# A change to a kernel

A Trainium2 kernel in Tile for eight cores. Each change is traced through the code before it is run; then its result is given, and at the end why.

## The inputs

From the reference program:

~~~python
D_MODEL = 1024
BATCH = 1
SEQ = 1024
DEPTH = 1
HEAD_DIM = 64
DA_HEADS = 8
DA_V_DIM = 2 * HEAD_DIM
NSA_HEADS = 16
NSA_GROUPS = 2
NSA_HPG = NSA_HEADS // NSA_GROUPS
CMP_BLOCK = 32
CMP_STRIDE = 16
CMP_HIDDEN = 256
SLC_BLOCK = 64
SLC_TOPN = 16
WIN = 512
Q_BLOCK = 128
SLC_Q_BLOCK = 64
D_FF = 2816
ROPE_THETA = 10000.0
EPS = 1e-6
NEG_INF = -1e30
FORCE_SCORE = 1e9
DA_QK_W = DA_HEADS * 2 * HEAD_DIM
DA_V_W = DA_HEADS * DA_V_DIM
NSA_Q_W = NSA_HEADS * HEAD_DIM
NSA_KV_W = NSA_GROUPS * HEAD_DIM
NSA_GATE_W = 3 * NSA_HEADS
IN_WIDTHS = (DA_QK_W, DA_QK_W, DA_V_W, NSA_Q_W) + (NSA_KV_W,) * 6 + (NSA_GATE_W, D_MODEL, D_MODEL)
D_IN = sum(IN_WIDTHS)
kernel_name = 'hybrid_diffattn_nsa_macaron'
_drawn_inputs = setup_float32
def setup_float32(seed: int = 0) -> dict:
    key = jax.random.key(0)
    ks = jax.random.split(key, 24)
    f32 = jnp.float32
    def w(k, shape, fan_in):
        return jax.random.normal(k, shape, f32) * fan_in ** -0.5
    def gain(k, shape):
        return 1.0 + 0.05 * jax.random.normal(k, shape, f32)
    return {
        'x': jax.random.normal(ks[0], (BATCH, SEQ, D_MODEL), f32),
        'ffn1_norm': gain(ks[1], (DEPTH, D_MODEL)),
        'ffn1_w1': w(ks[2], (DEPTH, D_MODEL, D_FF), D_MODEL),
        'ffn1_w3': w(ks[3], (DEPTH, D_MODEL, D_FF), D_MODEL),
        'ffn1_w2': w(ks[4], (DEPTH, D_FF, D_MODEL), D_FF),
        'mix_norm': gain(ks[5], (DEPTH, D_MODEL)),
        'w_in': w(ks[6], (DEPTH, D_MODEL, D_IN), D_MODEL),
        'da_lambda': 0.1 * jax.random.normal(ks[7], (DEPTH, 4, HEAD_DIM), f32),
        'da_head_norm': gain(ks[8], (DEPTH, DA_HEADS, DA_V_DIM)),
        'cmp_pos': 0.1 * jax.random.normal(ks[9], (DEPTH, 2, CMP_BLOCK, HEAD_DIM), f32),
        'cmp_w1': w(ks[10], (DEPTH, 2, CMP_BLOCK * HEAD_DIM, CMP_HIDDEN), CMP_BLOCK * HEAD_DIM),
        'cmp_w2': w(ks[11], (DEPTH, 2, CMP_HIDDEN, HEAD_DIM), CMP_HIDDEN),
        'w_proj_da': w(ks[12], (DEPTH, DA_V_W, D_MODEL), DA_V_W),
        'w_proj_nsa': w(ks[13], (DEPTH, NSA_Q_W, D_MODEL), NSA_Q_W),
        'w_out': w(ks[14], (DEPTH, D_MODEL, D_MODEL), D_MODEL),
        'ffn2_norm': gain(ks[15], (DEPTH, D_MODEL)),
        'ffn2_w1': w(ks[16], (DEPTH, D_MODEL, D_FF), D_MODEL),
        'ffn2_w3': w(ks[17], (DEPTH, D_MODEL, D_FF), D_MODEL),
        'ffn2_w2': w(ks[18], (DEPTH, D_FF, D_MODEL), D_FF),
        'final_norm': gain(ks[19], (D_MODEL,)),
    }
def setup_float32(seed=0):
    import zlib
    import numpy as np
    out = dict(_drawn_inputs(seed))
    spreads = {}
    factors = {'da_head_norm': 3.021, 'cmp_pos': 3.813, 'ffn2_norm': 3.138}
    for name, (base, spread) in spreads.items():
        noise = np.random.default_rng([zlib.crc32(name.encode()), seed]).standard_normal(out[name].shape)
        drawn = base * np.exp(spread * noise) if base else spread * noise
        out[name] = __import__('jax').numpy.asarray(drawn.astype(out[name].dtype))
    for name, factor in factors.items():
        out[name] = (out[name] * factor).astype(out[name].dtype)
    return out
def setup_inputs():
    return {k: jnp.asarray(v).astype(jnp.bfloat16) for k, v in setup_float32(0).items()}
~~~

## The kernel

This version passes the check below. Parts that the changes do not touch are left out, as marked.

~~~python
import numpy as np
import ml_dtypes
from concourse import mybir
import concourse.bass as bass
from concourse import masks
from concourse.libnrt import PhysicalAddress, get_dma_mask_from_physical, logical_to_physical_core_id
from concourse.kernels.custom_comms.mesh import tile_mesh_alltoall_device, tile_mesh_allgather_device
AF = mybir.ActivationFunctionType
AX = mybir.AxisListType
OP = mybir.AluOpType
BF = mybir.dt.bfloat16
F32 = mybir.dt.float32
G = [list(range(8))]
EPS = 1e-6
LIMIT = int(np.float32(560.0).view(np.int32))
def input_shard_spec():
    return {
        "x": (None, ("core_a", "core_b"), None),
        "ffn1_w1": (None, None, "hbm"),
        "ffn1_w3": (None, None, "hbm"),
        "ffn1_w2": (None, "hbm", None),
        "ffn2_w1": (None, None, "hbm"),
        "ffn2_w3": (None, None, "hbm"),
        "ffn2_w2": (None, "hbm", None),
        "da_head_norm": (None, ("core_a", "core_b", "hbm"), None),
    }
def peer(arm, rank):
    lg = arm.logical - arm.logical % 8 + rank
    ph = logical_to_physical_core_id(lg % 128, arm.node_id_4 & 1, trn_type="TRN2")
    return ph, PhysicalAddress.from_phys(ph)
def rope_table():
    i = (np.arange(128) % 32).astype(np.float32)
    inv = (1.0 / (np.float32(10000.0) ** (i * 2.0 / 64.0))).astype(np.float32)
    ang = np.arange(1024, dtype=np.float32)[None, :] * inv[:, None]
    return np.stack([np.cos(ang), np.sin(ang)], axis=1).astype(ml_dtypes.bfloat16)
def kernel(tc, ins, outs):
    nc = tc.nc
    with tc.sbuf_pool(name="c", bufs=1) as cp, tc.sbuf_pool(name="w", bufs=15) as wp, \
            tc.sbuf_pool(name="t", bufs=2) as tp, tc.sbuf_pool(name="p", bufs=8) as ptp, \
            tc.psum_pool(name="big", bufs=2) as pbig, tc.psum_pool(name="o", bufs=2) as po, \
            tc.psum_pool(name="m", bufs=2) as pm:
        with tc.manual_schedule(engines={mybir.EngineType.PE, mybir.EngineType.Activation, mybir.EngineType.DVE}):
            body(tc, nc, ins, outs, cp, wp, tp, ptp, pbig, po, pm)
def body(tc, nc, ins, outs, cp, wp, tp, ptp, pbig, po, pm):
# ... lines 45 to 48 left out
    wz = cp.tile([128, 512], BF, name="wz")
    nc.vector.memset(wz[:], 0.0)
    warm = cp.tile([128, 2], F32, name="warm")
    nc.vector.memset(warm[:], 0.0)
    def keep_warm(n):
        ps = po.tile([128, 512], F32, name="o")
        for _ in range(n):
            nc.tensor.matmul(ps[:], lhsT=wz[:, 0:128], rhs=wz[:], start=True, stop=True)
    keep_warm(7)
    growr = cp.tile([128, 4096], BF, name="growr", tag="sdb")
    hgr = cp.tile([1, 128], BF, name="hgr")
    for i, nm in enumerate(("ffn1_norm", "mix_norm", "ffn2_norm")):
        nc.scalar.dma_start(out=growr[0:1, i * 1024:(i + 1) * 1024], in_=ins[nm][:, :])
    nc.scalar.dma_start(out=growr[0:1, 3072:4096], in_=ins["final_norm"][:].unsqueeze(0))
    nc.scalar.dma_start(out=hgr[:], in_=ins["da_head_norm"][0])
    xo = cp.tile([128, 1024], BF, name="xo", tag="xo")
    xt = cp.tile([128, 1024], BF, name="xt", tag="xt")
# ... lines 66 to 69 left out
    ident_t = cp.tile([128, 128], BF, name="ident")
    masks.make_identity(nc, ident_t[:])
    ident = ident_t[:]
    ones = cp.tile([1, 128], BF, name="ones")
    nc.gpsimd.memset(ones[:], 1.0)
    mhalf = cp.tile([128, 8], F32, name="mhalf")
    nc.gpsimd.memset(mhalf[:], -0.5)
    dmas = []
    def stream_dma(out, in_):
        d = nc.sync.dma_start(out=out, in_=in_)
        if len(dmas) >= 3:
            tc.add_manual_dep(d.ins, dmas[-3].ins.name, sdep, reason="keep the DMA queue short")
        dmas.append(d)
        return d
    gates_dma = {}
    def wload(shape, src):
        n = int(np.prod(shape))
        t = wp.tile([128, 2048], BF, name="w")
        v = t[:, 0:n]
        if len(shape) == 2:
            v = v.rearrange("p (a b) -> p a b", a=shape[0])
        stream_dma(v, src)
        return v
    def load_ffn(nm):
        w1 = ins[nm + "_w1"][0].rearrange("(n p) f -> p n f", p=128)
        w3 = ins[nm + "_w3"][0].rearrange("(n p) f -> p n f", p=128)
        w2 = ins[nm + "_w2"][0].rearrange("(n p) d -> p n d", p=128)
        l1 = []
        for c in range(0, 8, 2):
            a = wload([8, 256], w1[:, :, c * 128:(c + 2) * 128])
            b = wload([8, 256], w3[:, :, c * 128:(c + 2) * 128])
            for i in range(2):
                l1.append([[v[:, kd, i * 128:(i + 1) * 128] for kd in range(8)] for v in (a, b)])
        ab = []
        for w in (w1, w3):
            hv = [wload([4, 384], w[:, 4 * h:4 * h + 4, 1024:1408]) for h in range(2)]
            ab.append(hv)
        for i in range(3):
            l1.append([[hv[kd // 4][:, kd % 4, i * 128:(i + 1) * 128] for kd in range(8)] for hv in ab])
        l2 = []
        for c in range(0, 11, 2):
            m = min(2, 11 - c)
            a = wload([m, 1024], w2[:, c:c + m, :])
            for i in range(m):
                l2.append(a[:, i, :])
        return l1, l2
    grow = [cp.tile([128, 1024], BF, name=f"grow{i}") for i in range(4)]
    def gain_mm(i, n, out):
        nc.tensor.matmul(out, lhsT=ones[:], rhs=growr[0:1, i * 1024 + n * 512:i * 1024 + (n + 1) * 512], start=True, stop=True)
    for n in range(2):
        ps = pm.tile([128, 512], F32, name="m")
        gain_mm(0, n, ps[:])
        (nc.vector.tensor_copy if n else nc.scalar.copy)(grow[0][:, n * 512:(n + 1) * 512], ps[:])
    def v4(ap):
        return ap.rearrange("p (a b) -> p a b", a=4)
    class Norm:
        def __init__(self, g, w):
            self.g, self.w = g, w
            self.r = None
            self.ss = [tp.tile([128, 1], F32, name=f"ss{w}{n}") for n in range(1024 // w)]
            self.xg = [tp.tile([128, w], BF, name=f"xg{w}{n}", tag=f"xg{w}{n}", bufs=1 if w == 256 else 2) for n in range(1024 // w)]
        def square(self, n, src, dve=False):
            junk = tp.tile([128, 512], BF, name=f"junk{int(dve)}", bufs=1)[:, 0:self.w]
            if dve:
                nc.vector.scalar_tensor_tensor(out=junk, in0=src, scalar=1.0, in1=src, op0=OP.mult, op1=OP.mult, accum_out=self.ss[n][:])
            else:
                nc.scalar.activation(junk, src, AF.Square, accum_out=self.ss[n][:])
        def scale(self, n, src):
            nc.vector.tensor_tensor(self.xg[n][:], src, self.g[:, n * self.w:(n + 1) * self.w], op=OP.mult)
        def sumsq(self):
            for n in range(0, 1024 // self.w, 2):
                r = tp.tile([128, 1], F32, name="rs")
                nc.vector.tensor_scalar(r[:], self.ss[n][:], self.ss[n + 1][:], 1024 * EPS, op0=OP.add, op1=OP.add) if n == 0 else \
                    nc.vector.scalar_tensor_tensor(out=r[:], in0=self.ss[n][:], scalar=self.ss[n + 1][:], in1=self.r[:], op0=OP.add, op1=OP.add)
                self.r = r
            return self.r
        def prep(self):
            self.sumsq()
            nc.gpsimd.tensor_tensor(self.r[:], self.r[:], mhalf[:, 0:1], op=OP.pow)
        def finish(self, dst):
            if self.r is None:
                self.prep()
            r = self.r
            dg = tp.tile([128, 128], BF, name="dg")
            self.dg = nc.vector.tensor_scalar(dg[:], ident, r[:], 32.0, op0=OP.mult, op1=OP.mult)
            for n in range(2):
                ps = pm.tile([128, 512], F32, name="m")
                for c in range(4):
                    nc.tensor.matmul(ps[:, c * 128:(c + 1) * 128], lhsT=self.xg[(4 * n + c) * 128 // self.w][:, (4 * n + c) * 128 % self.w:(4 * n + c) * 128 % self.w + 128], rhs=dg[:], start=True, stop=True)
                if n == 0:
                    self.last = nc.scalar.copy(dst[n][:], v4(ps[:]))
                else:
                    nc.vector.tensor_copy(dst[n][:], v4(ps[:]))
    def hpair(nm, **kw):
        return [cp.tile([128, 4, 128], BF, name=f"{nm}{n}", **({"tag": f"{kw['tag']}{n}"} if kw else {})) for n in range(2)]
    def join(own, oth):
        h = [cp.tile([128, 4, 256], BF, name=f"hj{n}", tag=f"hj{n}") for n in range(2)]
        for n in range(2):
            nc.vector.tensor_copy(h[n][:, :, 0:128], own[n][:])
        for n in range(2):
            nc.vector.tensor_copy(h[n][:, :, 128:256], oth[n][:])
        return h
    def pair_send(rxs, srcs, stream):
        with tc.collective(replica_groups=G, shared_outs=[a[:] for a in rxs], sems=1, stream=stream) as cc:
            for arm in tc.SwitchCoreId([mybir.EngineType.Pool], n=256):
                ph, pa = peer(arm, (arm.logical % 8) ^ 1)
                for rx, src in zip(rxs, srcs):
                    cc.remote_dma(rx[:], src[:], remote_sem=cc.sems[0], pid=pa.pnc, routing_id=pa.rid,
                                  dma_engine_mask=get_dma_mask_from_physical(arm.pa.phys, ph))
            cc.wait_inc(cc.sems[0], 16 * len(rxs), acquire=[a[:] for a in rxs])
    def quarter_ps(q):
        return (po if q < 2 else pm).tile([128, 512], F32, name="o" if q < 2 else "m")
    def ffn(hown, hoth, W, xin, xs, stream, consume, mid=None, ahead=2):
        l1, l2 = W
        gs = [ptp.tile([128, 2, 512], BF, name="pt") for _ in range(6)]
        g = [gs[f // 2][:, f % 2, 0:256] for f in range(11)]
        early = []
        for f in range(ahead):
            if f < 2:
                ps = pm.tile([128, 512], F32, name="m")[:]
            elif f % 2 == 0:
                wide = pbig.tile([128, 1024], F32, name="big")
                ps = wide[:, 0:512]
            else:
                ps = wide[:, 512:1024]
            early.append(ps)
            for w in range(2):
                for kd in range(8):
                    nc.tensor.matmul(ps[:, w * 256:w * 256 + 128], lhsT=l1[f][w][kd], rhs=hown[kd // 4][:, kd % 4, :], start=(kd == 0), stop=(kd == 7))
        hT = join(hown, hoth)
        for f in range(11):
            if f < ahead:
                ps = early[f]
                for w in range(2):
                    for kd in range(8):
                        nc.tensor.matmul(ps[:, w * 256 + 128:w * 256 + 256], lhsT=l1[f][w][kd], rhs=hoth[kd // 4][:, kd % 4, :], start=(kd == 0), stop=(kd == 7))
            else:
                ps = pm.tile([128, 512], F32, name="m")[:]
                for w in range(2):
                    for kd in range(8):
                        nc.tensor.matmul(ps[:, w * 256:w * 256 + 256], lhsT=l1[f][w][kd], rhs=hT[kd // 4][:, kd % 4, :], start=(kd == 0), stop=(kd == 7))
            s = tp.tile([128, 256], BF, name="sil")
            self_last[0] = nc.scalar.activation(s[:], ps[:, 0:256], AF.Silu)
            nc.vector.tensor_tensor(g[f], s[:], ps[:, 256:512], op=OP.mult)
        if mid is not None:
            mid()
        part = [cp.tile([128, 512], BF, name=f"part{n}", tag=f"part{n}") for n in range(2)]
        recv = [cp.tile([128, 512], BF, name=f"recv{stream}{n}") for n in range(2)]
        for n in range(2):
            ps = pbig.tile([128, 1024], F32, name="big")
            for f in range(11):
                nc.tensor.matmul(ps[:, 0:512], lhsT=g[f][:, 128:256], rhs=l2[f][:, n * 512:(n + 1) * 512], start=(f == 0), stop=(f == 10))
            (nc.vector.tensor_copy if n == 0 else nc.scalar.copy)(part[n][:], ps[:, 0:512])
        pair_send(recv, part, stream)
        for q in range(4):
            nc.vector.scalar_tensor_tensor(out=xs[q][:], in0=recv[q // 2][:, (q % 2) * 256:(q % 2 + 1) * 256], scalar=0.5, in1=xin[q], op0=OP.mult, op1=OP.add)
        for q in range(4):
            ps = quarter_ps(q)
            for f in range(11):
                nc.tensor.matmul(ps[:, 0:256], lhsT=g[f][:, 0:128], rhs=l2[f][:, q * 256:(q + 1) * 256], start=(f == 0), stop=(f == 10))
            nc.vector.scalar_tensor_tensor(out=xs[q][:], in0=ps[:, 0:256], scalar=0.5, in1=xs[q][:], op0=OP.mult, op1=OP.add)
            consume(q)
    self_last = [None, None]
    keep_warm(7)
    W1 = load_ffn("ffn1")
    hpr = [hpair("ho", tag="ho"), hpair("ht", tag="ht")]
    nms = [Norm(grow[0], 512) for _ in range(2)]
    for i, xx in enumerate((xo, xt)):
        for n in range(2):
            nms[i].square(n, xx[:, n * 512:(n + 1) * 512], dve=(n == 1))
        for n in range(2):
            nms[i].scale(n, xx[:, n * 512:(n + 1) * 512])
        nms[i].prep()
    for i in range(2):
        nms[i].finish(hpr[i])
    def gain_row(i, after):
        for n in range(2):
            ps = po.tile([128, 512], F32, name="o")
            gain_mm(i, n, ps[:])
            ev = nc.scalar.copy(grow[i][:, n * 512:(n + 1) * 512], ps[:])
            tc.add_manual_dep(ev.ins, after.ins.name, ndep, reason="off the critical path")
    gain_row(1, nms[1].last)
    mats = cp.tile([128, 2560], BF, name="mats", tag="mats")
    def mat(i):
        return mats[:, i * 128:(i + 1) * 128]
    m0 = nc.gpsimd.memset(mats[:, 128:1280], 0.0)
    tc.add_manual_dep(m0.ins, nms[1].dg.ins.name, sdep, reason="GpSimd free for the first norms")
    id3 = ident.rearrange("p (c d) -> p c d", c=2)
    m3 = [mat(i).rearrange("p (c d) -> p c d", c=2) for i in range(10)]
    nc.gpsimd.tensor_scalar(m3[1][:, :, 0:32], id3[:, :, 32:64], -1.0, None, op0=OP.mult)
    nc.gpsimd.tensor_copy(m3[1][:, :, 32:64], id3[:, :, 0:32])
    for g in range(2):
        for e in range(2):
# ... lines 263 to 265 left out
            nc.gpsimd.tensor_copy(m3[6 + 2 * g + e][:, e, :], id3[:, g, :])
    tri, far, cmask = mat(10), mat(11), mats[:, 1536:2560]
    m1 = nc.gpsimd.memset(mats[:, 1280:2560], 1.0)
    tc.add_manual_dep(m1.ins, nms[1].dg.ins.name, sdep, reason="GpSimd free for the first norms")
    nc.gpsimd.affine_select(out=tri, in_=tri, pattern=[[1, 128]], compare_op=OP.is_ge, fill=0.0, base=0, channel_multiplier=-1)
# ... lines 271 to 274 left out
    cs = cp.tile([128, 2, 128], BF, name="cs")
    nc.scalar.dma_start(out=cs[:], in_=cs_d[:, :, bass.ds(pid * 128, 128)])
    pos = cp.tile([32, 128], BF, name="pos")
    nc.scalar.dma_start(out=pos[:], in_=ins["cmp_pos"][0].rearrange("s (i r) d -> (s i) (r d)", r=2))
    cw2 = cp.tile([128, 2, 2, 128], BF, name="cw2")
# ... lines 280 to 283 left out
    lamb = cp.tile([128, 4, 64], BF, name="lamb")
    nc.scalar.dma_start(out=lamb[:], in_=ins["da_lambda"][0].unsqueeze(0).to_broadcast([128, 4, 64]))
    xs = [cp.tile([128, 256], F32, name=f"x1{n}") for n in range(4)]
    nmx = Norm(grow[1], 256)
    def mix_half(n):
        nmx.square(n, xs[n][:])
        nmx.scale(n, xs[n][:])
    ffn(hpr[0], hpr[1], W1, [xo[:, q * 256:(q + 1) * 256] for q in range(4)], xs, "s0", mix_half)
    hT = hpair("hm")
    hgp = pm.tile([128, 512], F32, name="m")
    nc.tensor.matmul(hgp[:, 0:1], lhsT=hgr[:], rhs=ones[0:1, 0:1], start=True, stop=True)
    hg = cp.tile([128, 1], F32, name="hg")
    nc.vector.tensor_scalar(hg[:], hgp[:, 0:1], 0.8 * 128 ** 0.5, None, op0=OP.mult)
    keep_warm(10)
    nmx.finish(hT)
    lt = cp.tile([128, 2, 64], F32, name="lt")
    l4 = lamb[:].rearrange("p (a b) d -> p a b d", b=2)
    nc.vector.tensor_tensor(lt[:], l4[:, :, 0, :], l4[:, :, 1, :], op=OP.mult)
    lsum = cp.tile([128, 2], F32, name="lsum")
    nc.vector.reduce_sum(lsum[:], lt[:], axis=AX.X)
    lexp = cp.tile([128, 2], F32, name="lexp")
    ex = nc.scalar.activation(lexp[:], lsum[:], AF.Exp)
    tc.add_manual_dep(ex.ins, nmx.last.ins.name, ndep, reason="table switch off the critical path")
    nlam = cp.tile([128, 1], F32, name="nlam")
    nc.vector.tensor_tensor(nlam[:], lexp[:, 1:2], lexp[:, 0:1], op=OP.subtract)
    nc.vector.tensor_scalar(nlam[:], nlam[:], -0.2, None, op0=OP.add)
    w_in = ins["w_in"][0].rearrange("(n p) f -> p n f", p=128)
    def load_cols(c0, c1):
        return [(c, min(256, c1 - c), wload([8, min(256, c1 - c)], w_in[:, :, c:c + min(256, c1 - c)])) for c in range(c0, c1, 256)]
# ... lines 313 to 317 left out
    sda = cp.tile([128, 4096], BF, name="sda", tag="sda")[:][:, 0:2048].rearrange("p (a b) -> p a b", a=8)
    rxa = cp.tile([128, 8, 256], BF, name="rxa")
    sdb = cp.tile([128, 8, 512], BF, name="sdb", tag="sdb")
    rxb = cp.tile([128, 8, 512], BF, name="rxb")
    sd2 = cp.tile([128, 8, 400], BF, name="sd2")
    rx2 = cp.tile([128, 8, 400], BF, name="rx2")
# ... lines 324 to 328 left out
    def colw(W, c, n):
        for c0, m, v in W:
            if c0 <= c and c + n <= c0 + m:
                return v[:, :, c - c0:c - c0 + n]
        raise AssertionError
    def projT(W, cols):
        ps = pm.tile([128, 512], F32, name="m")
        for i, c in enumerate(cols):
            w = colw(W, c, 128)
            for kd in range(8):
                nc.tensor.matmul(ps[:, i * 128:(i + 1) * 128], lhsT=w[:, kd, :], rhs=hT[kd // 4][:, kd % 4, :], start=(kd == 0), stop=(kd == 7))
        return ps
    ps = projT(Wsm, (4096, 4224, 4352, 4608))
    sm = tp.tile([128, 4, 128], BF, name="smr", bufs=1)
    nc.scalar.copy(sm[:], v4(ps[:]))
    ps = pm.tile([128, 512], F32, name="m")
# ... lines 345 to 354 left out
    ps = pm.tile([128, 512], F32, name="m")
# ... lines 356 to 365 left out
    rot = po.tile([128, 512], F32, name="o")
    nc.tensor.matmul(rot[:, 0:256], lhsT=mat(1), rhs=sm[:, 2:4, :], start=True, stop=True)
    Cb2, Sb2 = (cs[:, i, :].unsqueeze(1).to_broadcast([128, 2, 128]) for i in range(2))
    kt = [tp.tile([128, 2, 128], BF, name=f"kt{i}", tag=f"t{i + 1}") for i in range(2)]
    nc.vector.tensor_tensor(kt[0][:], sm[:, 2:4, :], Cb2, op=OP.mult)
    nc.vector.tensor_tensor(kt[1][:], rot[:, 0:256].rearrange("p (a b) -> p a b", a=2), Sb2, op=OP.mult)
    nc.vector.tensor_tensor(kt[0][:], kt[0][:], kt[1][:], op=OP.add)
    pvs = [pbig.tile([128, 1024], F32, name="big") for _ in range(2)]
    for n in range(4):
# ... lines 375 to 377 left out
    kk = po.tile([128, 512], F32, name="o")
    for g in range(2):
        nc.tensor.matmul(kk[:, g * 256:(g + 1) * 256], lhsT=mat(2 + g), rhs=kt[0][:], start=True, stop=True)
    nc.scalar.copy(sd2[:, 0:4, 0:128], v4(pvs[0][:, 0:512]))
    for i in range(2):
        for g in range(2):
            o = g * 256 + i * 128
            nc.scalar.copy(sdb[:, 4 * g:4 * g + 4, 256 + 128 * i:384 + 128 * i], kk[:, o:o + 128].unsqueeze(1).to_broadcast([128, 4, 128]))
    nc.scalar.copy(sd2[:, 4:8, 0:128], v4(pvs[1][:, 0:512]))
    tile_mesh_alltoall_device(tc, rx2[:], sd2[:], replica_groups=G, stream="a2")
    ready = []
    jobs = [(W, base, sd, off, b) for (W, base, sd, off) in ((Wqda, 0, sda, 0), (Wkda, 1024, sda, 128), (Wqns, 3072, sdb, 0)) for b in range(2)]
    def rope_in(job):
        W, base, sd, off, b = job
        ps = projT(W, [base + (4 * b + i) * 128 for i in range(4)])
        if base == 3072:
            raw = sdb[:, 4 * b:4 * b + 4, 128:256]
        else:
            rawt = tp.tile([128, 512], BF, name="raw", tag="raw")
            raw = v4(rawt[:])
        nc.scalar.copy(raw, v4(ps[:]))
        return raw
    def rope_out(job, raw):
        W, base, sd, off, b = job
        t1 = tp.tile([128, 512], BF, name="t1", tag="t1")
        t2 = tp.tile([128, 512], BF, name="t2", tag="t2")
        rot = po.tile([128, 512], F32, name="o")
        nc.tensor.matmul(rot[:, 0:512], lhsT=mat(1), rhs=raw, start=True, stop=True)
        nc.vector.tensor_tensor(v4(t1[:]), raw, Cb, op=OP.mult)
        nc.vector.tensor_tensor(v4(t2[:]), v4(rot[:, 0:512]), Sb, op=OP.mult)
        self_last[1] = nc.vector.tensor_tensor(sd[:, 4 * b:4 * b + 4, off:off + 128], v4(t1[:]), v4(t2[:]), op=OP.add)
        ready.append(self_last[1])
        if base == 1024 and b == 1:
            tile_mesh_alltoall_device(tc, rxa[:], sda, replica_groups=G, stream="a1")
    posT = cp.tile([128, 32], BF, name="posT")
    ug = cp.tile([128, 4, 64], F32, name="ug")
    nc.gpsimd.memset(ug[:], 0.0)
    gel = cp.tile([128, 4, 2, 64], BF, name="gel")
    kcBD = cp.tile([128, 128], BF, name="kcBD")
    kcs = [[cp.tile([128, 512], BF, name=f"kcs{s}", tag=f"part{s}"), tp.tile([128, 512], BF, name=f"kcu{s}", tag=f"t{s + 1}")] for s in range(2)]
    u2 = cp.tile([128, 4, 64], F32, name="u2")
    cpt = [cp.tile([128, 512], BF, name=f"cpt{n}") for n in range(2)]
    vcBD = cp.tile([128, 2, 65], BF, name="vcBD")
    gt = cp.tile([128, 8, 6], F32, name="gt")
# ... lines 422 to 425 left out
    def cmp_pos_t():
        pps = pm.tile([128, 1024], BF, name="m")
        nc.tensor.transpose(pps[:, 0:32], pos[:], ident[0:32, 0:32])
        nc.vector.tensor_copy(posT[:], pps[:, 0:32])
    def cmp_in():
        nc.scalar.activation(gt[:], rx2[:, :, 390:396], AF.Tanh, scale=0.5)
        nc.vector.tensor_scalar(gt[:], gt[:], 0.5, 0.5, op0=OP.mult, op1=OP.add)
        for s in range(2):
            for a in range(2):
                p = posT[:, s * 16 + 8 * a:s * 16 + 8 * a + 8].unsqueeze(1).unsqueeze(1).to_broadcast([128, 8, 8, 8])
                nc.vector.tensor_tensor(kcs[s][a][:].rearrange("p (a b i) -> p a b i", a=8, b=8),
                                        rx2[:, :, 262 + 64 * s:326 + 64 * s].rearrange("p a (b i) -> p a b i", b=8), p, op=OP.add)
    cmp_pos_t()
    raws = []
# ... lines 440 to 448 left out
    rope_out(jobs[5], raws[5])
    tile_mesh_alltoall_device(tc, rxb[:], sdb[:], replica_groups=G, stream="a4")
    cw1 = ins["cmp_w1"][0].rearrange("s (i p) h -> s p i h", p=128)
    n0 = len(dmas)
    Wc1 = [[wload([8, 256], cw1[s][:, 8 * a:8 * a + 8, :]) for a in range(2)] for s in range(2)]
    tc.add_manual_dep(dmas[n0 + 3].ins, ready[3].ins.name, sdep, reason="exchange first")
    Wga = load_cols(4912, 5936)
    Wgb = load_cols(5936, 6960)
    def load_rows(nm):
        src = ins[nm][0].rearrange("(n p) d -> p n d", p=128)
        r = []
        for c in range(0, 8, 2):
            a = wload([2, 1024], src[:, c:c + 2, :])
            r += [a[:, 0, :], a[:, 1, :]]
        return r
    Wpda = load_rows("w_proj_da")
    Wpns = load_rows("w_proj_nsa")
    Wout = load_rows("w_out")
    stream_dma(grow[2][:], ins["ffn2_norm"][:, :].to_broadcast([128, 1024]))
    stream_dma(grow[3][:], ins["final_norm"][:].unsqueeze(0).to_broadcast([128, 1024]))
    W2 = load_ffn("ffn2")
    hid = []
    def cmp_hidden(s):
        if s == 0:
            hid.append(pm.tile([128, 512], F32, name="m"))
        hp = hid[0]
        for c in range(2):
            for i in range(16):
                nc.tensor.matmul(hp[:, (2 * s + c) * 64:(2 * s + c) * 64 + 63], lhsT=Wc1[s][i // 8][:, i % 8, c * 128:(c + 1) * 128],
                                 rhs=kcs[s][i // 8][:, i:i + 8 * 62 + 1:8], start=(i == 0), stop=(i == 15))
    def cmp_poly():
        nc.vector.tensor_copy(ug[:, :, 0:63], hid[0][:, 0:256].rearrange("p (a b) -> p a b", a=4)[:, :, 0:63])
        nc.vector.scalar_tensor_tensor(out=u2[:], in0=ug[:], scalar=0.044715, in1=ug[:], op0=OP.mult, op1=OP.mult)
        nc.vector.scalar_tensor_tensor(out=u2[:], in0=u2[:], scalar=1.0, in1=ug[:], op0=OP.add, op1=OP.mult)
    def cmp_gelu():
        nc.scalar.activation(u2[:], u2[:], AF.Tanh, scale=0.7978845608028654)
        for e in range(2):
            nc.vector.scalar_tensor_tensor(out=gel[:, :, e, :], in0=u2[:], scalar=1.0, in1=ug[:], op0=OP.add, op1=OP.mult)
    def cmp_kv():
        kb = pm.tile([128, 512], F32, name="m")
        for c in range(2):
            nc.tensor.matmul(kb[:, 0:64], lhsT=cw2[:, 0, c, :], rhs=gel[:, c, 0, :], start=(c == 0), stop=(c == 1))
        for c in range(2):
            nc.tensor.matmul(kb[:, 64:128], lhsT=gel[:, 2 + c, :, :].rearrange("p e n -> p (e n)"), rhs=cw2[:, 1, c, 0:64], start=(c == 0), stop=(c == 1))
        return lambda: cmp_kv_out(kb)
    def cmp_kv_out(kb):
        for e in range(2):
            sl = slice(64 * e, 64 * e + 64)
            nc.vector.tensor_scalar(kcBD[sl, sl], kb[sl, 0:64], 0.5, None, op0=OP.mult)
            nc.vector.tensor_scalar(vcBD[sl, e, 0:64], kb[sl, 64:128], 0.5, None, op0=OP.mult)
    def cmp_scores(hf):
        ps = pm.tile([128, 512], F32, name="m")
        for s in range(4):
            nc.tensor.matmul(ps[:, s * 128:(s + 1) * 128], lhsT=kcBD[:], rhs=rxb[:, 4 * hf + s, 128:256], start=True, stop=True)
        sl = slice(hf * 512, (hf + 1) * 512)
        nc.scalar.activation(cpt[hf][:], ps[:], AF.Exp, scale=0.125)
        return lambda: nc.vector.tensor_tensor(cpt[hf][:], cpt[hf][:], cmask[:, sl], op=OP.mult)
    sy = [cp.tile([128, 8, 128], BF, name=f"sy{w}") for w in range(2)]
    ry = [cp.tile([128, 8, 128], BF, name=f"ry{w}") for w in range(2)]
    def blocks(qb, window):
        T = 2 * qb
        lst = []
        for a in range(0, T, 2):
            if window and a < T - 4:
                continue
            if window and a == T - 4:
                lst.append(([(a + 1, 0, 256, 0), (a, 0, 128, 256)], "far"))
            else:
                lst.append(([(a, 0, 256, 0), (a + 1, 0, 256, 256)], None))
        lst.append(([(T, 0, 256, 0), (T + 1, 128, 128, 256)], "diag"))
        return lst
    class Group:
# ... lines 521 to 536 left out
        def start(self):
            self.O = [po.tile([128, 512], F32, name="o") for _ in range(2)]
        def cmp(self):
            if self.kind == "ns":
                for i in range(2):
                    t = 2 * self.qb + i
                    mm = nc.tensor.matmul(self.O[i][:, 0:130], lhsT=cpt[t // 4][:, (t % 4) * 128:(t % 4 + 1) * 128],
                                          rhs=vcBD[:].rearrange("p a b -> p (a b)"), start=False, stop=False)
                    tc.add_manual_dep(mm.ins, self.first[i].ins.name, ndep, reason="bank start first")
                    self.lasts.setdefault(i, []).append(mm)
        def scores(self, u):
            (rx, qo, ko, _, _, _, _), pairs, mk, _, _ = u
            ps = pbig.tile([128, 2, 512], F32, name="big")
# ... lines 550 to 558 left out
            pt = ptp.tile([128, 2, 512], BF, name="pt")
            nc.scalar.activation(pt[:, :, 0:wd], ps[:, :, 0:wd], AF.Exp, scale=0.125)
            return pt
        def mask(self, u, pt):
            mk = u[2]
            if mk == "diag":
                v = pt[:].rearrange("p e (a b) -> p e a b", a=2)[:, :, :, 0:128]
                nc.vector.tensor_tensor(v, v, tri.unsqueeze(1).unsqueeze(1).to_broadcast([128, 2, 2, 128]), op=OP.mult)
            elif mk == "far":
                v = pt[:, :, 128:384].rearrange("p e (a b) -> p e a b", a=2)
                nc.vector.tensor_tensor(v, v, far.unsqueeze(1).unsqueeze(1).to_broadcast([128, 2, 2, 128]), op=OP.mult)
        def av(self, u, pt):
            (_, _, _, vo, vn, oc, _), pairs, mk, left, fin = u
            todo = sorted(((q0 + d) // 128, kc_, col + d) for (kc_, q0, n, col) in pairs for d in range(0, n, 128))
            for i, kc_, col in todo:
                left[i] -= 1
                for e in range(2):
# ... lines 576 to 581 left out
                    elif key not in self.first:
                        tc.add_manual_dep(mm.ins, f.ins.name, ndep, reason="bank start first")
                    self.first[key] = mm
                    if left[i] == 0:
                        for l in self.lasts.get(i, []):
                            tc.add_manual_dep(mm.ins, l.ins.name, ndep, reason="bank stop last")
                        self.lasts.setdefault(i, []).append(mm)
        def finish(self):
            if self.kind == "da":
                ts = []
                for i in range(2):
                    Ov = self.O[i][:, 0:258].rearrange("p (e c) -> p e c", e=2)
                    rl = tp.tile([128, 2], F32, name="rl")
                    nc.vector.reciprocal(rl[:], Ov[:, :, 128])
                    t = tp.tile([128, 2, 128], F32, name="dat")
                    nc.vector.tensor_tensor(t[:], Ov[:, :, 0:128], rl[:].unsqueeze(2).to_broadcast([128, 2, 128]), op=OP.mult)
                    ts.append(t)
                def combine():
                    for i in range(2):
                        ov = oda[:, 2 * self.qb + i, :]
                        nc.vector.scalar_tensor_tensor(out=ov, in0=ts[i][:, 1, :], scalar=nlam[:], in1=ts[i][:, 0, :], op0=OP.mult, op1=OP.add)
                    da_square([2 * self.qb, 2 * self.qb + 1])
                return combine
            ts, rls = [], []
            Ovs = [self.O[i][:, 0:390].rearrange("p (x c) -> p x c", x=6) for i in range(2)]
            for i in range(2):
                rl = tp.tile([128, 6], F32, name="nrl")
                if self.qb == 0 and i == 0:
                    nc.vector.tensor_scalar(rl[:], Ovs[i][:, :, 64], 1e-30, None, op0=OP.max)
                    nc.vector.reciprocal(rl[:], rl[:])
                else:
                    nc.vector.reciprocal(rl[:], Ovs[i][:, :, 64])
                rls.append(rl)
            for i in range(2):
                rl = rls[i]
                nc.vector.tensor_tensor(rl[:].rearrange("p (b h) -> p b h", b=3), rl[:].rearrange("p (b h) -> p b h", b=3),
                                        gt[:, 2 * self.qb + i, :].rearrange("p (h b) -> p b h", b=3), op=OP.mult)
                t = tp.tile([128, 6, 64], BF, name="nst", bufs=4)
                nc.vector.tensor_tensor(t[:], Ovs[i][:, :, 0:64], rl[:].unsqueeze(2).to_broadcast([128, 6, 64]), op=OP.mult)
                ts.append(t)
            return ts
        def out_t(self, ts):
            tr = pm.tile([128, 512], F32, name="m")
            for i in range(2):
                tv = ts[i][:].rearrange("p (b h) d -> p b (h d)", b=3)
                for b in range(3):
                    nc.tensor.matmul(tr[:, i * 128:(i + 1) * 128], lhsT=tv[:, b, :], rhs=ident, start=(b == 0), stop=(b == 2))
            return lambda: nc.vector.tensor_copy(sy[1][:, 2 * self.qb:2 * self.qb + 2, :], tr[:, 0:256].rearrange("p (a b) -> p a b", a=2))
    gab = cp.tile([128, 2, 1024], BF, name="gab", tag="gab")
    def merge_gate(gi, n):
        w = (Wga, Wgb)[gi][n][2]
        ps = pm.tile([128, 512], F32, name="m")
        for kd in range(8):
            nc.tensor.matmul(ps[:, 0:256], lhsT=hT[kd // 4][:, kd % 4, :], rhs=w[:, kd, :], start=(kd == 0), stop=(kd == 7))
        return lambda: nc.scalar.activation(gab[:, gi, n * 256:(n + 1) * 256], ps[:, 0:256], AF.Tanh, scale=0.5)
    sdo = cp.tile([128, 2048], F32, name="oda", tag="sda")
    oda = sdo[:, 0:1024].rearrange("p (a b) -> p a b", a=8)
    dss = tp.tile([128, 8], F32, name="dss", bufs=1)
    da = {}
    def da_square(tiles):
        for i in tiles:
            junk = tp.tile([128, 8, 128], BF, name="dsq", bufs=1)[:, 0, :]
            nc.vector.scalar_tensor_tensor(out=junk, in0=oda[:, i, :], scalar=1.0, in1=oda[:, i, :], op0=OP.mult, op1=OP.mult, accum_out=dss[:, i:i + 1])
    def da_norm(yda):
        nc.vector.tensor_scalar(dss[:], dss[:], 128 * EPS, None, op0=OP.add)
        nc.gpsimd.tensor_tensor(dss[:], dss[:], mhalf[:], op=OP.pow)
        nc.gpsimd.tensor_tensor(yda[:], oda, dss[:].unsqueeze(2).to_broadcast([128, 8, 128]), op=OP.mult)
    def da_out(yda, tr):
        for i in range(8):
            nc.tensor.transpose(tr[:, i * 128:(i + 1) * 128], yda[:, i, :], ident)
        nc.vector.tensor_scalar(sy[0][:], tr[:].rearrange("p (a b) -> p a b", a=8), hg[:], None, op0=OP.mult)
    def da_norm_a():
        da["y"] = tp.tile([128, 8, 128], BF, name="day", bufs=1)
        da_norm(da["y"])
    def da_out_a():
        da_out(da["y"], pm.tile([128, 1024], BF, name="m"))
    ind = cp.tile([128, 2], BF, name="ind")
# ... lines 659 to 661 left out
    indf = cp.tile([128, 2], F32, name="indf")
    nc.gpsimd.tensor_copy(indf[:], ind[:])
    fl = cp.tile([128, 8], F32, name="fl")
    flb = [cp.tile([128, 1], BF, name=f"flb{w}") for w in range(2)]
    flr = [cp.tile([1, 1], F32, name=f"flr{w}") for w in range(2)]
# ... lines 667 to 669 left out
    def norm_sq(k):
        squares[k] = []
        for h in range(2 if k < 5 else 1):
            q = tp.tile([128, 512], BF, name="nsq", tag="raw")
            if k < 5:
                rx, o = norm_src[k]
                v = rx[:, 4 * h:4 * h + 4, o:o + 128]
                (nc.gpsimd if k < 4 else nc.vector).tensor_tensor(v4(q[:]), v, v, op=OP.mult)
            else:
                nc.vector.tensor_tensor(q[:, 0:128], kcBD[:], kcBD[:], op=OP.mult)
            squares[k].append(q)
    def norm_max(k):
        ps = pm.tile([128, 512], F32, name="m")
        n = 8 if k < 5 else 1
        for s in range(n):
            nc.tensor.matmul(ps[:, 2 * s:2 * s + 2], lhsT=squares[k][s // 4][:, (s % 4) * 128:(s % 4 + 1) * 128], rhs=ind[:], start=True, stop=True)
        return lambda: nc.vector.reduce_max(fl[:, k:k + 1], ps[:, 0:2 * n], axis=AX.X)
    def norm_red(w):
        nc.vector.reduce_max(flb[w][:], fl[:, 0:2] if w == 0 else fl[:, 2:6], axis=AX.X)
    def norm_all(w):
        tr = pm.tile([128, 1024], BF, name="m")
        nc.tensor.transpose(tr[0:1, 0:128], flb[w][:], ident)
        return lambda: nc.vector.reduce_max(flr[w][:], tr[0:1, 0:128], axis=AX.X)
    def norm_flag(w):
        flag.append(nc.values_load(flr[w][:].bitcast(mybir.dt.int32), skip_runtime_bounds_check_because="only compared with the limit"))
    def exact(w):
        fb = cp.tile([128, 2048], F32, name="fb", tag="sdb")
        S = fb[:, 0:1024]
# ... lines 698 to 700 left out
        ps = pbig.tile([128, 1024], F32, name="big")
        O = po.tile([128, 512], F32, name="o")
        tr = pm.tile([128, 1024], BF, name="m")
        mx = tp.tile([128, 2], F32, name="fmx")
        r = tp.tile([128, 2], F32, name="fr")
        P = tp.tile([128, 8, 128], BF, name="fP", tag="dsq", bufs=1)
        Pf = P[:].rearrange("p a b -> p (a b)")
        pt = tp.tile([128, 8, 128], BF, name="day", bufs=1)
        y = tp.tile([128, 2, 128], F32, name="dat")
        yb = tp.tile([128, 128], BF, name="ns1")
        def strip(v, n, step, base):
            nc.gpsimd.memset(v, 0.0)
            nc.gpsimd.affine_select(out=v, in_=v, pattern=[[-step, n]], compare_op=OP.is_ge, fill=-1e30, base=base, channel_multiplier=1)
# ... lines 714 to 718 left out
        def soft(rx, qo, ko, e, t, vo, vn, mask):
            nc.vector.tensor_scalar(yb[:].unsqueeze(1), rx[:, bass.ds(t, 1), qo:qo + 128], indf[:, e:e + 1], None, op0=OP.mult)
            for h in range(2):
                nc.tensor.matmul(ps[:, h * 512:(h + 1) * 512], lhsT=yb[:], rhs=rx[:, 4 * h:4 * h + 4, ko:ko + 128], start=True, stop=True)
            nc.vector.tensor_tensor(S, ps[:], mask[:, bass.ds(896 - 128 * t, 1024)], op=OP.add)
            nc.vector.reduce_max(mx[:, 0:1], S, axis=AX.X)
            nc.vector.tensor_scalar(mx[:, 0:1], mx[:, 0:1], -0.125, None, op0=OP.mult)
            nc.scalar.activation(Pf, S, AF.Exp, scale=0.125, bias=mx[:, 0:1])
            for j in range(8):
                nc.tensor.transpose(tr[:, j * 128:(j + 1) * 128], P[:, j, :], ident)
            nc.vector.tensor_copy(pt[:].rearrange("p a b -> p (a b)"), tr[:])
            for j in range(8):
                nc.tensor.matmul(O[:, 0:vn], lhsT=pt[:, j, :], rhs=rx2[:, j, vo:vo + vn], start=(j == 0), stop=(j == 7))
            nc.vector.reciprocal(r[:, 0:1], O[:, vn - 1:vn])
        with tc.For_i(0, 8) as t:
            if w == 0:
# ... lines 735 to 738 left out
                nc.vector.tensor_scalar(r[:, 0:1], r[:, 0:1], nlam[:], None, op0=OP.mult)
                nc.vector.scalar_tensor_tensor(out=ov, in0=O[:, 0:128].unsqueeze(1), scalar=r[:, 0:1], in1=ov, op0=OP.mult, op1=OP.add)
            else:
                g = gt[:, bass.ds(t, 1), :].rearrange("p a (h b) -> p (a b) h", b=3)
                nc.vector.tensor_copy(yb[:].unsqueeze(1), rxb[:, bass.ds(t, 1), 128:256])
                nc.tensor.matmul(ps[:, 0:128], lhsT=yb[:], rhs=kcBD[:], start=True, stop=True)
                S2 = S[:, 0:128].rearrange("p (e n) -> p e n", e=2)
                nc.vector.tensor_tensor(S2, ps[:, 0:128].rearrange("p (e n) -> p e n", e=2),
                                        cmpm[:, bass.ds(56 - 8 * t, 64)].unsqueeze(1).to_broadcast([128, 2, 64]), op=OP.add)
                nc.vector.reduce_max(mx[:], S2, axis=AX.X)
                nc.vector.tensor_scalar(r[:], mx[:], -1e29, None, op0=OP.is_gt)
                nc.vector.tensor_tensor(r[:], r[:], g[:, 0, :], op=OP.mult)
                nc.vector.tensor_scalar(mx[:], mx[:], -0.125, None, op0=OP.mult)
                for e in range(2):
                    nc.scalar.activation(P[:, 0, 64 * e:64 * e + 64], S2[:, e, :], AF.Exp, scale=0.125, bias=mx[:, e:e + 1])
                nc.tensor.transpose(tr[:, 0:128], P[:, 0, :], ident)
                nc.vector.tensor_copy(pt[:, 0, :], tr[:, 0:128])
                nc.tensor.matmul(O[:, 0:130], lhsT=pt[:, 0, :], rhs=vcBD[:].rearrange("p a b -> p (a b)"), start=True, stop=True)
                nc.vector.reciprocal(mx[:], O[:, 0:130].rearrange("p (e c) -> p e c", e=2)[:, :, 64])
                nc.vector.tensor_tensor(r[:], r[:], mx[:], op=OP.mult)
                for e in range(2):
                    nc.vector.tensor_scalar(y[:, 0, 64 * e:64 * e + 64], O[:, 65 * e:65 * e + 64], r[:, e:e + 1], None, op0=OP.mult)
                for e in range(2):
                    for b, (ko, vo, mask) in ((1, (256, 130, causal)), (2, (384, 196, window))):
                        soft(rxb, 0, ko, e, t, vo, 65, mask)
                        nc.vector.tensor_tensor(r[:, 0:1], r[:, 0:1], g[:, b, e:e + 1], op=OP.mult)
                        yv = y[:, 0, 64 * e:64 * e + 64]
                        nc.vector.scalar_tensor_tensor(out=yv, in0=O[:, 0:64], scalar=r[:, 0:1], in1=yv, op0=OP.mult, op1=OP.add)
                nc.vector.tensor_copy(yb[:], y[:, 0, :])
                nc.tensor.transpose(tr[:, 0:128], yb[:], ident)
                nc.vector.tensor_copy(sy[1][:, bass.ds(t, 1), :], tr[:, 0:128].unsqueeze(1))
        if w == 0:
# ... lines 771 to 775 left out
    for kind, order in (("da", (3, 0, 2, 1)), ("ns", (2, 0, 3, 1))):
        for qb in order:
            gr = Group(kind, qb)
            for j, u in enumerate(gr.units):
                flat.append((gr, u, j == 0, j == len(gr.units) - 1))
    gates = [lambda gi=gi, n=n: merge_gate(gi, n) for gi in range(2) for n in range(4)]
    def hid1():
        cmp_hidden(1)
        return cmp_poly
    at = {3: [lambda: cmp_hidden(0)], 4: [hid1], 6: [cmp_gelu], 8: [cmp_kv], 11: [lambda: cmp_scores(1)], 12: [lambda: cmp_scores(0)]}
    for k, u in enumerate((9, 11, 13, 15, 17, 20, 22, 24)):
        at.setdefault(u, []).append(gates[k])
    for k, (u0, u1) in enumerate(((3, 6), (6, 9), (11, 15), (15, 18), (19, 21), (21, 22))):
        at.setdefault(u1, []).append(lambda k=k: norm_max(k))
        at.setdefault(u0, []).append(lambda k=k: norm_sq(k))
# ... lines 791 to 795 left out
    def send(w):
        with tc.If(flag[w] > LIMIT, preferred_fallthrough_block=False):
            exact(w)
        tile_mesh_alltoall_device(tc, ry[w][:], sy[w][:], replica_groups=G, stream=f"a3{w}")
    pda = []
    def proj(w, n, ps):
        for c in range(8):
            nc.tensor.matmul(ps, lhsT=ry[w][:, c, :], rhs=(Wpda, Wpns)[w][c][:, n * 512:(n + 1) * 512], start=(c == 0), stop=(c == 7))
# ... lines 804 to 806 left out
    LA = 2
    n_u = len(flat)
    for i in range(-LA, n_u):
# ... lines 810 to 821 left out
        if i >= 0:
# ... lines 823 to 825 left out
            if isl:
                y = gr.finish()
                if gr.kind == "ns":
                    if i == n_u - 1:
                        pda.append(pbig.tile([128, 1024], F32, name="big"))
                        proj(0, 0, pda[0][:, 0:512])
                        gr.out_t(y)()
                    else:
                        later.setdefault(i + 2, []).append(lambda gr=gr, y=y: gr.out_t(y))
                else:
                    post.append(y)
                if gr.kind == "da" and flat[i + 1][0].kind == "ns":
# ... lines 838 to 852 left out
    for n in range(2):
        md = tp.tile([128, 512], BF, name="md0", tag="t1")
        nc.vector.scalar_tensor_tensor(out=md[:], in0=gab[:, 0, n * 512:(n + 1) * 512], scalar=1.0, in1=pda[0][:, n * 512:(n + 1) * 512], op0=OP.add, op1=OP.mult)
        das.append(md)
    keep_warm(4)
    mgs = []
    for n in range(2):
        sl = slice(n * 512, (n + 1) * 512)
        ps = pbig.tile([128, 1024], F32, name="big")
        proj(1, n, ps[:, 0:512])
        md = tp.tile([128, 512], BF, name="md1", tag="t2")
        nc.vector.scalar_tensor_tensor(out=md[:], in0=gab[:, 1, sl], scalar=1.0, in1=ps[:, 0:512], op0=OP.add, op1=OP.mult)
        mg = tp.tile([128, 512], BF, name="mg", tag="raw")
        nc.vector.tensor_tensor(mg[:], das[n][:], md[:], op=OP.add)
        mgs.append(mg)
    mt = []
    for n in range(2):
        tr = pm.tile([128, 1024], BF, name="m")
        for c in range(4):
            nc.tensor.transpose(tr[:, c * 128:(c + 1) * 128], mgs[n][:, c * 128:(c + 1) * 128], ident)
        mT = tp.tile([128, 4, 128], BF, name="mT")
        nc.scalar.copy(mT[:], v4(tr[:, 0:512]))
        mt.append(mT)
        if n == 0:
            keep_warm(4)
    nc.scalar.activation(warm[:], mt[1][:, 3, 0:2], AF.Silu)
    nm2 = Norm(grow[2], 256)
    for q in range(4):
        sl = slice(q * 256, (q + 1) * 256)
        ps = quarter_ps(q)
        for c in range(8):
            nc.tensor.matmul(ps[:, 0:256], lhsT=mt[c // 4][:, c % 4, :], rhs=Wout[c][:, sl], start=(c == 0), stop=(c == 7))
        nc.vector.scalar_tensor_tensor(out=xs[q][:], in0=ps[:, 0:256], scalar=0.5, in1=xs[q][:], op0=OP.mult, op1=OP.add)
        nm2.square(q, xs[q][:])
        nm2.scale(q, xs[q][:])
    h2 = hpair("h2", tag="ho")
    h2r = hpair("h2r")
    keep_warm(10)
    nm2.finish(h2)
    pair_send(h2r, h2, "s1")
    allr = [cp.tile(sh, BF, name=f"allr{q}", tag=t) for q, (sh, t) in enumerate((([128, 8, 512], "sdb"), ([128, 8, 512], "sda"), ([128, 8, 256], "gab"), ([128, 8, 320], "mats")))]
    allr = [t[:].rearrange("p a b -> p (a b)")[:, 0:2048].rearrange("p (a b) -> p a b", a=8) for t in allr]
    rs8 = cp.tile([128, 8, 1], F32, name="rs8")
    nmf = Norm(grow[3], 256)
    def fin(n):
        nmf.scale(n, xs[n][:])
        tile_mesh_allgather_device(tc, allr[n], nmf.xg[n][:], "R p f -> S p R f", replica_groups=G, stream=f"g{n}")
        nmf.square(n, xs[n][:])
    def mid():
        w = nc.scalar.activation(warm[:], mhalf[:, 0:2], AF.Abs_reciprocal_sqrt)
        tc.add_manual_dep(w.ins, self_last[0].ins.name, ndep, reason="table switch after the last silu")
    ffn(h2, h2r, W2, [t[:] for t in xs], xs, "s2", fin, mid, 4)
    r = nmf.sumsq()
    rr = tp.tile([128, 1], F32, name="r32")
    nc.scalar.activation(rr[:], r[:], AF.Abs_reciprocal_sqrt, scale=1.0 / 1024)
    tile_mesh_allgather_device(tc, rs8[:], rr[:], "R p f -> S p R f", replica_groups=G, stream="g2")
    dst = outs[0][0].rearrange("(r p) d -> p r d", p=128)
    for c in range(8):
        o = ptp.tile([128, 1024], BF, name="pt")
        for q in range(4):
            if c >= 6:
                nc.scalar.mul(o[:, q * 256:(q + 1) * 256], allr[q][:, c, :], rs8[:, c, :])
            else:
                nc.vector.tensor_scalar(o[:, q * 256:(q + 1) * 256], allr[q][:, c, :], rs8[:, c, :], None, op0=OP.mult)
        nc.sync.dma_start(out=dst[:, c, :], in_=o[:])
~~~

## The check

Each version is built for the chip and then run in the instruction-level simulator with its race detector on. The run must end, and the outputs must be finite and agree with the reference within bounds. A version can fail by a data race, a semaphore race, a deadlock, NaN or inf, wrong values, a read of memory that it has not written, or a refusal by the build. The simulator fills memory that was never written with NaN and refuses most reads of bytes that still belong to an earlier tile. Tile gives a tile its slot at its first write; tiles of one tag take their slots in the order in which the code first writes them, while other ready work may be reordered; a deadlock over slots is found when the kernel is built.

## Change 1, to the kernel above

~~~diff
--- before.py
+++ after.py
@@ -179,7 +179,7 @@
             cc.wait_inc(cc.sems[0], 16 * len(rxs), acquire=[a[:] for a in rxs])
     def quarter_ps(q):
         return (po if q < 2 else pm).tile([128, 512], F32, name="o" if q < 2 else "m")
-    def ffn(hown, hoth, W, xin, xs, stream, consume, mid=None, ahead=2):
+    def ffn(hown, hoth, W, xin, xs, stream, consume, mid=None, ahead=2, lag=1):
         l1, l2 = W
         gs = [ptp.tile([128, 2, 512], BF, name="pt") for _ in range(6)]
         g = [gs[f // 2][:, f % 2, 0:256] for f in range(11)]
@@ -221,14 +221,20 @@
                 nc.tensor.matmul(ps[:, 0:512], lhsT=g[f][:, 128:256], rhs=l2[f][:, n * 512:(n + 1) * 512], start=(f == 0), stop=(f == 10))
             (nc.vector.tensor_copy if n == 0 else nc.scalar.copy)(part[n][:], ps[:, 0:512])
         pair_send(recv, part, stream)
-        for q in range(4):
-            nc.vector.scalar_tensor_tensor(out=xs[q][:], in0=recv[q // 2][:, (q % 2) * 256:(q % 2 + 1) * 256], scalar=0.5, in1=xin[q], op0=OP.mult, op1=OP.add)
+        pq = []
+        def add(q):
+            nc.tensor.matmul(pq[q][:, 0:256], lhsT=ident, rhs=recv[q // 2][:, (q % 2) * 256:(q % 2 + 1) * 256], start=False, stop=True)
+            nc.vector.scalar_tensor_tensor(out=xs[q][:], in0=pq[q][:, 0:256], scalar=0.5, in1=xin[q], op0=OP.mult, op1=OP.add)
+            consume(q)
         for q in range(4):
             ps = quarter_ps(q)
+            pq.append(ps)
             for f in range(11):
-                nc.tensor.matmul(ps[:, 0:256], lhsT=g[f][:, 0:128], rhs=l2[f][:, q * 256:(q + 1) * 256], start=(f == 0), stop=(f == 10))
-            nc.vector.scalar_tensor_tensor(out=xs[q][:], in0=ps[:, 0:256], scalar=0.5, in1=xs[q][:], op0=OP.mult, op1=OP.add)
-            consume(q)
+                nc.tensor.matmul(ps[:, 0:256], lhsT=g[f][:, 0:128], rhs=l2[f][:, q * 256:(q + 1) * 256], start=(f == 0), stop=False)
+            if q >= lag:
+                add(q - lag)
+        for q in range(4 - lag, 4):
+            add(q)
     self_last = [None, None]
     keep_warm(7)
     W1 = load_ffn("ffn1")
@@ -891,27 +897,31 @@
     nm2.finish(h2)
     pair_send(h2r, h2, "s1")
     allr = [cp.tile(sh, BF, name=f"allr{q}", tag=t) for q, (sh, t) in enumerate((([128, 8, 512], "sdb"), ([128, 8, 512], "sda"), ([128, 8, 256], "gab"), ([128, 8, 320], "mats")))]
-    allr = [t[:].rearrange("p a b -> p (a b)")[:, 0:2048].rearrange("p (a b) -> p a b", a=8) for t in allr]
-    rs8 = cp.tile([128, 8, 1], F32, name="rs8")
+    allr = [t[:].rearrange("p a b -> p (a b)")[:, 0:8 * w].rearrange("p (a b) -> p a b", a=8) for t, w in zip(allr, (256, 256, 256, 258))]
+    last = tp.tile([128, 258], BF, name="xr", bufs=1)
     nmf = Norm(grow[3], 256)
+    def gather(n):
+        tile_mesh_allgather_device(tc, allr[n], last[:] if n == 3 else nmf.xg[n][:], "R p f -> S p R f", replica_groups=G, stream=f"g{n}")
     def fin(n):
-        nmf.scale(n, xs[n][:])
-        tile_mesh_allgather_device(tc, allr[n], nmf.xg[n][:], "R p f -> S p R f", replica_groups=G, stream=f"g{n}")
         nmf.square(n, xs[n][:])
+        if n < 3:
+            nmf.scale(n, xs[n][:])
+            gather(n)
+        else:
+            nc.vector.tensor_tensor(last[:, 0:256], xs[3][:], grow[3][:, 768:1024], op=OP.mult)
     def mid():
         w = nc.scalar.activation(warm[:], mhalf[:, 0:2], AF.Abs_reciprocal_sqrt)
         tc.add_manual_dep(w.ins, self_last[0].ins.name, ndep, reason="table switch after the last silu")
-    ffn(h2, h2r, W2, [t[:] for t in xs], xs, "s2", fin, mid, 4)
+    ffn(h2, h2r, W2, [t[:] for t in xs], xs, "s2", fin, mid, 4, 0)
     r = nmf.sumsq()
-    rr = tp.tile([128, 1], F32, name="r32")
-    nc.scalar.activation(rr[:], r[:], AF.Abs_reciprocal_sqrt, scale=1.0 / 1024)
-    tile_mesh_allgather_device(tc, rs8[:], rr[:], "R p f -> S p R f", replica_groups=G, stream="g2")
+    nc.scalar.activation(last[:, 256:258].bitcast(F32), r[:], AF.Abs_reciprocal_sqrt, scale=1.0 / 1024)
+    gather(3)
     dst = outs[0][0].rearrange("(r p) d -> p r d", p=128)
     for c in range(8):
         o = ptp.tile([128, 1024], BF, name="pt")
         for q in range(4):
             if c >= 6:
-                nc.scalar.mul(o[:, q * 256:(q + 1) * 256], allr[q][:, c, :], rs8[:, c, :])
+                nc.scalar.mul(o[:, q * 256:(q + 1) * 256], allr[q][:, c, 0:256], allr[3][:, c, 256:258].bitcast(F32))
             else:
-                nc.vector.tensor_scalar(o[:, q * 256:(q + 1) * 256], allr[q][:, c, :], rs8[:, c, :], None, op0=OP.mult)
+                nc.vector.tensor_scalar(o[:, q * 256:(q + 1) * 256], allr[q][:, c, 0:256], allr[3][:, c, 256:258].bitcast(F32), None, op0=OP.mult)
         nc.sync.dma_start(out=dst[:, c, :], in_=o[:])
~~~

### Trace

1. The diff, hunk by hunk.
 - Signature: `lag=1` is added to `ffn`.
 - Quarter loop: the four `recv` additions on VectorE go. A matmul `lhsT=ident, rhs=recv[...]` now closes each quarter's accumulation group in `pq[q]` (tags "o" and "m"). One VectorE instruction then forms `xs[q]`, and `consume(q)` moves into `add`.
 - Tail buffers: `allr` views get widths 256, 256, 256, 258. `rs8` and `r32` go, and `last` [128, 258] BF comes with tag "xr".
 - `fin`: `square` now precedes `scale`, and quarter 3 is scaled into `last`.
 - Second `ffn` call: lag 0.
 - Tail: the reciprocal root is written to `last[:, 256:258].bitcast(F32)`, and gather 3 comes after it. The output loop reads its scalar from `allr[3][:, c, 256:258].bitcast(F32)`.

2. Loop indices.
 - Lag 1: q=0 only appends. q=1 calls `add(0)`, q=2 calls `add(1)`, q=3 calls `add(2)`. Then `range(3, 4)` calls `add(3)`.
 - Lag 0: each trip calls `add(q)` after `pq.append(ps)`, and `range(4, 4)` is empty.
 - Each quarter is added exactly once and `pq[q]` always exists.

3. Does an open group lose its `has_written` bits? `quarter_ps` gives q=0 and q=1 two "o" tiles and q=2 and q=3 two "m" tiles. Both pools have two buffers, and each tile is one 2 KiB bank. With lag 1, group 0 is open while group 1's f=0 matmul uses `start=True`. The Trainium skill's PSUM page says such a start clears only the bank that it writes. Banks differ, so group 0's bits survive. The identity matmul has `start=False` and covers the same columns 0:256 on all 128 partitions, so it adds to the sum. The question closes with the two-buffer pools.

4. Is the sum the same? The product `ident.T @ recv` is `recv`, and PSUM accumulates in fp32. The old form was 0.5·recv + xin, then plus 0.5·ps. The new one is 0.5·(ps + recv) + xin. The `recv` slice is `recv[q//2][:, (q%2)*256:(q%2+1)*256]`, as in the removed line: q=0 takes recv0 0:256 and q=3 takes recv1 256:512. In the second call `xin[q]` is `xs[q]`, now read once and overwritten in place by the same elementwise instruction. Values agree.

5. Operand legality. `ident` is a [128, 128] BF tile made before either call, and `recv` is BF in SBUF. The moving operand is 256 wide and the output fits one bank. The VectorE instruction has one PSUM tensor input (`pq[q]`) and one SBUF input, with SBUF output. No rule is broken.

6. Can the PE wait on `recv` for ever? In PE order the 22 matmuls for `part` (two halves of 11) precede the quarters. `part` is then copied by VectorE and ScalarE, and `pair_send` follows. The PE stops at `add(0)` for the peer's data, and that peer sent its data before its own `add(0)`. `cc.wait_inc(cc.sems[0], 16 * len(rxs), acquire=...)` covers both `recv` tiles, so every identity matmul inherits that acquire. Neither send needs a quarter's result. VectorE likewise waits only for a matmul that depends on the exchange. No cycle appears.

7. Slots with the delay. In the first call pq[2] takes an "m" slot after the f=9 and f=10 tiles have been read by Silu and the multiply. `hgp`, the next "m" tile, needs pq[2] released, whose reader belongs to `add(2)`, earlier in code than `hgp`. `keep_warm(10)` needs pq[0], which `add(0)` has read. The second call gives both pools the same two quarters. Each release precedes the reuse in the PE's order.

8. Who writes `last`? VectorE writes columns 0:256 in `fin(3)` with `grow[3][:, 768:1024]`, exactly the slice `scale` would use. ScalarE writes columns 256:258 after `sumsq`. `gather(3)` reads all 258 after both writes, in code order, on a tracked tile. No column is left unwritten. `nmf.xg[3]` is neither written nor read, so it takes no slot.

9. Are `ss` values ready at `sumsq`? `square(n, ...)` runs for n=0 to 3, including 3, before the `if`. `sumsq` reads ss0, ss1, then ss2, ss3. Reordering `square` before `scale` changes no operand, since both only read `xs[n]`.

10. Alignment of the fp32 scalar. In `last` it starts at byte 512. In `allr[3]` it starts at byte 516c+512: 512 for c=0, 2064 for c=3, 4124 for c=7. All are multiples of 4, which satisfies the SBUF page's element-size rule. Two BF elements become one F32 element, giving [128, 1] for both users. The partition row holds 8·320 = 2560 BF elements, also a whole number of fp32 words.

11. Bounds of the views. 8·258 = 2064 lies within the 2560 elements of the "mats" tile. 2048 fits 4096, 4096 and gab's 2048. The loop reads `0:256` of each, so for allr[3] the trailing pair stays out of the product. Rank c's scale and rank c's data arrive in the same row block.

12. The gather carries fp32 bits as two bf16 elements. Could the low half look like a bf16 NaN? Its exponent field is all ones for about one pattern in 256, so some of the 1024 gathered values may. No printed engine instruction reads those halves as bf16: the gather moves them and the consumers bitcast back. A plain copy keeps bytes. Whether the simulator inspects moved elements for NaN by dtype is not stated, and the Trainium skill does not say. This remains the principal uncertainty.

13. Collective sequence. Streams g0 to g3 are each used once. The removed gather shared "g2". Gather 3 moves after `sumsq` on every core alike, and its target has the "mats" tag, whose earlier readers come earlier in code. Output reads of allr[3] follow gather 3, and the scale now comes from that gather too, so the removed `rs8` wait is replaced.

14. Space. `last` adds 516 bytes before padding while `rs8` and `r32` go. Growth is under half a KiB, and the full total cannot be formed with lines left out.

15. Weighing. The accumulation, indices, slots and waits close. The riskiest new access is the fp32 scalar carried in the gathered BF row, closed on bytes and order by `gather(3)` following the activation into `last[:, 256:258]`. A NaN check on the moved halves is possible but rests on no printed line. The forecast is that the version passes.

Verdict before the run: it passes the check (chance of passing: 71 in 100).

### Result

The version produced NaN or inf.

~~~text
concourse.bass_interp.WorkerFailure: Worker process crashed during simulation: 1 (exit code 1), 2 (exit code 1), 4 (exit code 1), 5 (exit code 1), 6 (exit code 1), 7 (exit code 1)
Worker 1 raised bass_rust.NonfiniteError: xr_3741 has 1 nan elements, 0.0030281007751937986%
(The other workers' errors are in this exception's `raised`, and on stderr.)
~~~

## Trying a fix

Step 12. The message's `xr` is `last`: 1 NaN in 128·258 = 33024 elements is 0.0030281%. A repair must keep the scale fp32 wherever it is moved, so `last` and its target `allr[3]` both become F32, with the data columns viewed as BF.

~~~diff
--- before.py
+++ after.py
@@ -897,7 +897,9 @@
     nm2.finish(h2)
     pair_send(h2r, h2, "s1")
-    allr = [cp.tile(sh, BF, name=f"allr{q}", tag=t) for q, (sh, t) in enumerate((([128, 8, 512], "sdb"), ([128, 8, 512], "sda"), ([128, 8, 256], "gab"), ([128, 8, 320], "mats")))]
-    allr = [t[:].rearrange("p a b -> p (a b)")[:, 0:8 * w].rearrange("p (a b) -> p a b", a=8) for t, w in zip(allr, (256, 256, 256, 258))]
-    last = tp.tile([128, 258], BF, name="xr", bufs=1)
+    allr = [cp.tile(sh, F32 if q == 3 else BF, name=f"allr{q}", tag=t) for q, (sh, t) in enumerate((([128, 8, 512], "sdb"), ([128, 8, 512], "sda"), ([128, 8, 256], "gab"), ([128, 8, 160], "mats")))]
+    allr = [t[:].rearrange("p a b -> p (a b)")[:, 0:8 * w].rearrange("p (a b) -> p a b", a=8) for t, w in zip(allr, (256, 256, 256, 129))]
+    last = tp.tile([128, 129], F32, name="xr", bufs=1)
+    def gathered(q, c):
+        return allr[3][:, c, 0:128].bitcast(BF) if q == 3 else allr[q][:, c, 0:256]
     nmf = Norm(grow[3], 256)
     def gather(n):
@@ -909,5 +911,5 @@
             gather(n)
         else:
-            nc.vector.tensor_tensor(last[:, 0:256], xs[3][:], grow[3][:, 768:1024], op=OP.mult)
+            nc.vector.tensor_tensor(last[:, 0:128].bitcast(BF), xs[3][:], grow[3][:, 768:1024], op=OP.mult)
     def mid():
         w = nc.scalar.activation(warm[:], mhalf[:, 0:2], AF.Abs_reciprocal_sqrt)
@@ -915,5 +917,5 @@
     ffn(h2, h2r, W2, [t[:] for t in xs], xs, "s2", fin, mid, 4, 0)
     r = nmf.sumsq()
-    nc.scalar.activation(last[:, 256:258].bitcast(F32), r[:], AF.Abs_reciprocal_sqrt, scale=1.0 / 1024)
+    nc.scalar.activation(last[:, 128:129], r[:], AF.Abs_reciprocal_sqrt, scale=1.0 / 1024)
     gather(3)
     dst = outs[0][0].rearrange("(r p) d -> p r d", p=128)
@@ -922,6 +924,6 @@
         for q in range(4):
             if c >= 6:
-                nc.scalar.mul(o[:, q * 256:(q + 1) * 256], allr[q][:, c, 0:256], allr[3][:, c, 256:258].bitcast(F32))
+                nc.scalar.mul(o[:, q * 256:(q + 1) * 256], gathered(q, c), allr[3][:, c, 128:129])
             else:
-                nc.vector.tensor_scalar(o[:, q * 256:(q + 1) * 256], allr[q][:, c, 0:256], allr[3][:, c, 256:258].bitcast(F32), None, op0=OP.mult)
+                nc.vector.tensor_scalar(o[:, q * 256:(q + 1) * 256], gathered(q, c), allr[3][:, c, 128:129], None, op0=OP.mult)
         nc.sync.dma_start(out=dst[:, c, :], in_=o[:])
~~~

Read as fp32, a pair of finite bf16 values takes its exponent from the upper one, so it is never NaN or inf, and the scale is itself finite. Row bytes stay 516 and the `mats` tile stays 5120 bytes. The new risk is the bitcast from F32 to BF, which must double the last dimension; a later race hidden by this stop is also possible. Both weigh less than the closed fault. Chance of passing: 84 in 100.

The patched version passed the check.

The run confirms that the F32 typing passes; the patched version was not run on a chip. The same 516 bytes per row move as before, so the patch quiets a typed test and changes no value. The F32 `allr[3]` was not tried apart from the F32 `last`. The patch keeps every part of the change. "A repair must keep the scale fp32" is too strong: two finite bf16 parts, summed after the gather, would also avoid the pattern.

## Why change 1 failed

The deciding rule is that the simulator tests contents under the dtype of the access, here bf16. The message names the tile, and its percentage fits one NaN among the 33024 bf16 elements of `last`; it prints neither the dtype nor the element's bits. Likely `gather(3)` raised it, as its source is `last[:]`. Before the change, `rr` and `rs8` were F32.

On a chip only the checker objects: the DMA page makes a copy a memcpy when dtypes match, and the readers bitcast the scale back to `F32`.

The trace in hindsight. Step 12 reached the cause and kept it as the principal uncertainty, but weighed it too lightly. It derived one pattern in 256 over 1024 values, did not draw the count of about four expected, and argued "No printed engine instruction reads those halves as bf16: the gather moves them". That assumed a gather does not count as a typed read. The printed operand is `last[:]`, a bf16 access over all 258 columns, and the check lists NaN or inf as a failure. If the low bits are evenly spread, the chance that all 1024 halves escape is about 2 per cent, so the verdict hung on whether moved data is tested.

Step 10 also miscounts: for c=3, 516c+512 is 2060, not 2064. It is still a multiple of 4, so the alignment conclusion holds. Step 15 wrongly treats byte alignment and write order as closing the packed scalar. Its remark that a NaN check "rests on no printed line" is also false, since the check's list of failures and the gather's bf16 operand are both printed.

To carry over. When a change packs fp32 bits into a bf16 tile that is then moved whole, check each half as a bf16 value: low halves look like NaN or inf about once in 256. Declaring the tile F32 and bitcasting the finite bf16 part avoids this in the simulator's check.
